# A change to a kernel

A Trainium2 kernel in Tile. Each change is traced through the code before it is run; then its result is given, and at the end why.

## The inputs

From the reference program:

~~~python
D_MODEL = 1024
BATCH = 1
SEQ = 2048
DEPTH = 1
DEC_BATCH = 8
DEC_SEQ = 4
PAST_LEN = 16384
PAGE_SIZE = 128
N_BRANCH = 4
BRANCH_W = D_MODEL // 2
CONV_W = 4
EPS = 1e-6
SSD_HEADDIM = 64
SSD_HEADS = BRANCH_W // SSD_HEADDIM
SSD_GROUPS = 2
SSD_RPG = SSD_HEADS // SSD_GROUPS
SSD_STATE = 64
SSD_CONV_CH = BRANCH_W + 2 * SSD_GROUPS * SSD_STATE
SSD_CHUNK = 128
S5_GROUP = 16
S5_GROUPS = BRANCH_W // S5_GROUP
S5_STATE = 64
ML_HEADS = 4
ML_HEADDIM = BRANCH_W // ML_HEADS
ML_CHUNK = 128
HG_HEADS = 4
HG_HEADDIM = BRANCH_W // HG_HEADS
HG_CHUNK = 64
IN_SPLITS = (BRANCH_W, SSD_CONV_CH, SSD_HEADS,
             BRANCH_W, BRANCH_W,
             BRANCH_W, BRANCH_W, BRANCH_W, ML_HEADS, ML_HEADS,
             BRANCH_W, BRANCH_W, BRANCH_W, BRANCH_W,
             N_BRANCH * D_MODEL)
D_IN = sum(IN_SPLITS)
kernel_name = "hybrid_ssd_s5_mlstm_hgrn2_decode_step"
F32 = jnp.float32
_first_inputs = setup_inputs
_narrow_inputs = setup_inputs
~~~

The reference program's inputs, by name, type and shape:

~~~text
x_prompt: float32 [1, 2048, 1024]
x_sample: float32 [8, 4, 1024]
state_ssd_conv: float32 [1, 8, 3, 768]
state_ssd: float32 [1, 8, 8, 64, 64]
state_s5_re: float32 [1, 8, 32, 64]
state_s5_im: float32 [1, 8, 32, 64]
state_mlstm_conv: float32 [1, 8, 3, 512]
state_mlstm_C: float32 [1, 8, 4, 128, 128]
state_mlstm_n: float32 [1, 8, 4, 128]
state_mlstm_m: float32 [1, 8, 4]
state_hgrn: float32 [1, 8, 4, 128, 128]
norm_w: float32 [1, 1024]
w_in: float32 [1, 1024, 10000]
ssd_conv_w: float32 [1, 4, 768]
ssd_conv_b: float32 [1, 768]
ssd_dt_bias: float32 [1, 8]
ssd_A_log: float32 [1, 8]
ssd_D: float32 [1, 8]
ssd_norm_w: float32 [1, 512]
s5_A_re: float32 [1, 32, 64]
s5_A_im: float32 [1, 32, 64]
s5_B_re: float32 [1, 32, 64, 16]
s5_B_im: float32 [1, 32, 64, 16]
s5_C_re: float32 [1, 32, 16, 64]
s5_C_im: float32 [1, 32, 16, 64]
s5_D: float32 [1, 512]
s5_log_dt: float32 [1, 32]
s5_glu_w: float32 [1, 512, 512]
ml_conv_w: float32 [1, 4, 512]
ml_conv_b: float32 [1, 512]
ml_wq: float32 [1, 4, 128, 128]
ml_wk: float32 [1, 4, 128, 128]
ml_wv: float32 [1, 4, 128, 128]
ml_i_bias: float32 [1, 4]
ml_f_bias: float32 [1, 4]
ml_norm_w: float32 [1, 512]
ml_skip: float32 [1, 512]
hg_lb_logits: float32 [1, 512]
hg_norm_w: float32 [1, 512]
w_branch: float32 [1, 4, 512, 1024]
w_out: float32 [1, 1024, 1024]
final_norm_w: float32 [1024]
~~~

## The kernel

This version passes the check below. Parts that the changes do not touch are left out, as marked.

~~~python
import math
from contextlib import ExitStack
import numpy as np
import concourse.bass as bass
import concourse.tile as tile
from concourse import mybir
F = mybir.dt.float32
FR = mybir.dt.float32r
BF = mybir.dt.bfloat16
I32 = mybir.dt.int32
AF = mybir.ActivationFunctionType
OP = mybir.AluOpType
AX = mybir.AxisListType
PSUM = bass.MemoryType.PSUM
P = 128
NTOK = 2048
NS = 32
NB = 4
TB = 512
TX = TB + NS
# ... lines 21 to 23 left out
WIDX = dict(xbc=0, u=6, gate=10, cx=14, cz=18, co=22, df=26, di=30, dq=34, dg=38, merge=42)
# ... lines 25 to 30 left out
class K:
# ... lines 32 to 45 left out
        self.tm = self.pool("tm", 1)
        self.cm = self.pool("cm", 1)
        self.mp = self.pool("mp", 1)
        self.sp = self.pool("sp", 1)
# ... lines 50 to 56 left out
        self.dq = getattr(nc, DQ)
# ... lines 58 to 61 left out
        self.tri = c[:, CO["tri"]:CO["tri"] + P]
        self.tris = c[0:NS, CO["tris"]:CO["tris"] + NS]
# ... lines 64 to 83 left out
        for _ in range(3):
# ... lines 85 to 88 left out
    def role(self, tag, name):
        return self.mp.tile([P, 645], F, tag="r" + tag, name=name, bufs=ROLES[tag])
    def psum(self, shape, name, dense=False):
        pool = self.pp if dense else self.pm
        t = pool.tile([P, 512], F, tag="pj" if dense else "mx", name=name)
        return t
# ... lines 95 to 125 left out
    def proj_tm(self, nb, src, evac, name, width=256):
# ... lines 127 to 133 left out
    def token_major(self, nb, w, xhi, xlo, name, width, ks=(0, 4, 8)):
# ... lines 135 to 151 left out
            xt = self.tm.tile([P, 1280], F, tag="tm", name=f"xt{nb}_{c}", bufs=TMB)[:, :1024]
# ... lines 153 to 162 left out
                xt = self.tm.tile([P, 1280], F, tag="tm", name=f"xt0_{c}", bufs=TMB)[:, :1024]
# ... lines 164 to 190 left out
    def load_x(self, nb):
        nc = self.nc
        rs = self.xrs
        rb = self.cm.tile([P, TX], F, tag="cm", name=f"rb{nb}", bufs=CMB)
# ... lines 195 to 200 left out
        for k in range(KT):
            xr = self.cm.tile([P, TX], F, tag="t2", name=f"xr{nb}_{k}", bufs=T2B)[:, :TB]
# ... lines 203 to 211 left out
    def small_gates(self, nb):
        nc = self.nc
        ncc = 5 if nb == 0 else 4
        G = self.G
        gt = self.cm.tile([P, TX], F, tag="t2", name=f"gt{nb}", bufs=T2B)
        e, z, z2 = [gt[:, 80 * u:80 * u + 80].rearrange("p (c n) -> p c n", n=16) for u in range(3)]
        fl = lambda t: t[:, :ncc].rearrange("p c n -> p (c n)")
        g2, e2, zz, zz2 = fl(G), fl(e), fl(z), fl(z2)
        nc.vector.scalar_tensor_tensor(e2, g2, -1.0, g2, op0=OP.mult, op1=OP.min)
        nc.scalar.activation(e2, e2, AF.Exp)
# ... lines 222 to 229 left out
        self.dt = self.sp.tile([P, 5, 8], F, tag="dt", name=f"dt{nb}", bufs=2)
# ... lines 231 to 256 left out
    def gates(self, nb, i, first, last):
        nc = self.nc
        if last:
            self.mhi = [self.cm.tile([P, TX], F, tag="cm", name=f"mhi{nb}_{m}", bufs=CMB).bitcast(FR) for m in range(8)]
            self.mlo = [self.role(t, f"mlo{nb}_{m}")[:, :TX].bitcast(FR)
                        for m, t in enumerate("aabcdeff")]
        wb = None
        for m in range(8):
# ... lines 265 to 270 left out
            for (o, n) in self.slices(nb):
                a = self.acc[m][:, o:o + n]
                if not first:
                    th = self.cm.tile([P, TX], F, tag="t2", name=f"gth_{nb}_{i}_{m}_{o}", bufs=T2B)[:, :n]
# ... lines 275 to 286 left out
                if last:
                    mh = self.mhi[m][:, o:o + n]
                    nc.scalar.mul(mh, a, 0.5)
# ... lines 290 to 292 left out
    def out(self, nb):
# ... lines 294 to 296 left out
        ss = self.sp.tile([P, 4, 5], F, tag="oss", name=f"oss{nb}", bufs=1)
# ... lines 298 to 302 left out
        for nq in range(4):
            r = self.tm.tile([P, 5, 256], F, tag="tm", name=f"res{nb}_{nq}", bufs=TMB)
            cs = slice(nq * 256, (nq + 1) * 256)
            if end and nq % 2 == 0:
                fnw = self.cm.tile([P, TX], F, tag="cm", name=f"fnw{nb}_{nq}", bufs=CMB)[:, :512]
                nc.sync.dma_start(fnw, self.i["fnw"][nq * 256:nq * 256 + 512].partition_broadcast(P))
            nc.sync.dma_start(r[:, 0:4], self.i["x"][nb * TB:(nb + 1) * TB, cs].rearrange("(c p) n -> p c n", p=P))
            if nb == 0:
                nc.sync.dma_start(r[:NS, 4], self.i["x"][NTOK:NTOK + NS, cs])
# ... lines 312 to 328 left out
        v = self.sp.tile([P, 5], F, tag="ov", name=f"ov{nb}", bufs=1)
        v2 = self.sp.tile([P, 5], F, tag="ov2", name=f"ov2{nb}", bufs=1)
# ... lines 331 to 336 left out
        nc.sync.dma_start(fnw, self.i["fnw"].partition_broadcast(P))
        for nq in range(4):
            cs = slice(nq * 256, (nq + 1) * 256)
            for (c, o, m) in ch:
                nc.vector.scalar_tensor_tensor(res[nq][:m, c], res[nq][:m, c], rs[:m, c:c + 1], fnw[:m, cs],
                                               op0=OP.mult, op1=OP.mult)
            nc.sync.dma_start(self.o["y"][nb * TB:(nb + 1) * TB, cs].rearrange("(c p) n -> p c n", p=P), res[nq][:, 0:4])
            if nb == 0:
                nc.sync.dma_start(self.o["y"][NTOK:NTOK + NS, cs], res[nq][:NS, 4])
    def out_end(self, nb, nq, c, m, ss, res, fw):
# ... lines 347 to 352 left out
        elif nq == 3 and c in (1, 3, 4):
            lo = c - 1 if c < 4 else 4
            v = self.sp.tile([P, 5], F, tag="ov", name=f"ov{nb}_{c}", bufs=1)[:, :c + 1 - lo]
# ... lines 356 to 359 left out
            for u in (0, 1, 3, 2):
                r = res[u]
                for d in range(lo, c + 1):
                    a, b = r[:m, d], rs[:, d - lo:d - lo + 1]
                    if u in (1, 2):
                        nc.scalar.mul(a, a, b)
# ... lines 366 to 378 left out
    def conv_tile(self, nb, widx, halo, hin, hout, w, b, name, dst=None):
        nc = self.nc
        raw = self.cm.tile([P, RW], F, tag="raw", name=f"raw_{name}_{nb}", bufs=2)
# ... lines 382 to 394 left out
        acc = self.cm.tile([P, TX], F, tag="cm", name=f"cv_{name}_{nb}", bufs=CMB)
# ... lines 396 to 404 left out
        th = self.cm.tile([P, TX], F, tag="t2", name=f"th_{name}_{nb}", bufs=T2B)
        nc.scalar.activation(th[:, :T], acc[:, :T], AF.Tanh, scale=0.5)
        if dst is None:
            dst = [(acc[:, :T], slice(0, P))]
# ... lines 409 to 411 left out
    def ssd_setup(self):
# ... lines 413 to 417 left out
        self.ssd_h = cp.tile([P, 256], F, name="ssd_h")
        nc.vector.memset(self.ssd_h, 0.0)
        self.negA = cp.tile([P, 8], F, name="negA")
        nc.scalar.activation(self.negA, self.rv[:, 16:24], AF.Exp)
# ... lines 422 to 424 left out
    def ssd_inproj(self, nb):
# ... lines 426 to 428 left out
        for j in range(6):
            dst = None
            if j == 5:
                self.CTm = [self.cm.tile([P, TX], F, tag="cm", name=f"CT{nb}_{g}", bufs=CMB) for g in range(2)]
                dst = []
                for g in range(2):
                    nc.gpsimd.memset(self.CTm[g][64 - 64 * g:128 - 64 * g, :T], 0.0)
                    dst.append((self.CTm[g][64 * g:64 * g + 64, :T], slice(64 * g, 64 * g + 64)))
# ... lines 437 to 440 left out
    def ssd_z(self, nb):
        nc = self.nc
        self.zs = []
        self.G = G = self.sp.tile([P, 5, 16], F, tag="G", name=f"G{nb}", bufs=2)
        if nb == 0:
            nc.vector.memset(G, 0.0)
        for q in range(2):
            zt = self.tm.tile([P, 5, 256], F, tag="tm", name=f"zs{nb}_{q}", bufs=TMB)
            def evac(ps, c, m, zt=zt, b=slice(8 * q, 8 * q + 8)):
                nc.scalar.activation(zt[:m, c], ps[:, :256], AF.Tanh, scale=0.5)
                nc.vector.scalar_tensor_tensor(zt[:m, c], zt[:m, c], 1.0, ps[:, :256], op0=OP.add, op1=OP.mult)
                nc.vector.tensor_tensor(G[:m, c, b], ps[:, 256:264], self.rv[:m, b], op=OP.add)
            self.proj_tm(nb, self.i["wz"][2 * q:2 * q + 2], evac, f"z{q}", 264)
            self.zs.append(zt)
            yield
        self.small_gates(nb)
        yield
    def ssd_core(self, nb, c, m):
# ... lines 459 to 473 stand in the diff
            nc.tensor.matmul(pc[:, g, :m], BT, CT[g], start=True, stop=True)
        nc.tensor.transpose(pc[:, 2], BT, self.ident)
        Bt = self.mp.tile([P, P], F, tag="ssdB", name=f"Bt{nm}", bufs=2)[:m]
        nc.scalar.copy(Bt, pc[:, 2])
        px = self.psum(None, f"px{nm}")[:m]
# ... lines 479 to 500 stand in the diff
        y = self.role("d", f"y{nm}")[:m, :512]
        hv = lambda t: t.rearrange("p (h d) -> p h d", h=8)
        nc.vector.tensor_tensor(hv(y), hv(yo), self.ea[:m, c].unsqueeze(2).to_broadcast([m, 8, 64]), op=OP.mult)
        nc.vector.tensor_tensor(y, y, yi, op=OP.add)
        nc.gpsimd.tensor_tensor(y, xs, y, op=OP.add)
        for q in range(2):
            qs = slice(q * 256, (q + 1) * 256)
            nc.gpsimd.tensor_tensor(self.zs[q][:m, c], y[:, qs], self.zs[q][:m, c], op=OP.mult)
            nc.scalar.activation(xs[:, qs], self.zs[q][:m, c], AF.Square, accum_out=self.yss[:m, q, c:c + 1])
    def ssd_mix(self, nb):
        nc = self.nc
        ncc = 5 if nb == 0 else 4
        self.a_all = self.sp.tile([P, 5, 8], F, tag="a_all", name=f"a_all{nb}", bufs=1)
        self.dtq = self.sp.tile([P, 5, 8], F, tag="dtq", name=f"dtq{nb}", bufs=1)
        nc.vector.tensor_tensor(self.a_all[:, :ncc], self.dt[:, :ncc],
                                self.negA.unsqueeze(1).to_broadcast([P, ncc, 8]), op=OP.mult)
        nc.vector.tensor_scalar(self.dtq[:, :ncc], self.dt[:, :ncc], 0.125, None, op0=OP.mult)
        fl = lambda t: t.rearrange("p c h -> p (c h)")
        self.ea = self.sp.tile([P, 5, 8], F, tag="ea", name=f"ea{nb}", bufs=1)
        self.nac = self.sp.tile([P, 5, 8], F, tag="nac", name=f"nac{nb}", bufs=1)
        dec = self.sp.tile([P, 4, 4], F, tag="dec", name=f"dec{nb}", bufs=1)
        self.arow = [self.dp.tile([32, P], F, tag="arow", name=f"arow{nb}", bufs=2)]
        rows = self.cm.tile([P, TX], F, tag="t2", name=f"ssdr{nb}", bufs=T2B)
        pe = self.psum(None, f"pea{nb}")
        nc.tensor.matmul(pe[:, 0:32], self.tri, fl(self.a_all[:, 0:4]), start=True, stop=True)
        nc.tensor.matmul(pe[:, 32:64], self.ones, fl(self.a_all[:, 0:4]), start=True, stop=True)
        nc.scalar.activation(fl(self.ea[:, 0:4]), pe[:, 0:32], AF.Exp)
        for g in range(2):
# ... lines 529 to 534 stand in the diff
        if nb == 0:
            self.arow.append(self.dp.tile([8, NS], F, name="arows"))
            nc.tensor.matmul(pe[:NS, 64:72], self.tris, self.a_all[:NS, 4], start=True, stop=True)
            nc.scalar.activation(self.ea[:NS, 4], pe[:NS, 64:72], AF.Exp)
            nc.vector.tensor_scalar(self.nac[:NS, 4], pe[:NS, 64:72], -1.0, None, op0=OP.mult)
            nc.tensor.transpose(pe[:8, 256:256 + NS], self.nac[:NS, 4], self.ident[:NS, :NS])
            nc.scalar.mul(rows[:8, P:P + NS], pe[:8, 256:256 + NS], -1.0)
            self.dq.dma_start(self.arow[1], rows[:8, P:P + NS])
        self.yss = self.sp.tile([P, 2, 5], F, tag="yss", name=f"yss{nb}", bufs=1)
# ... lines 544 to 562 stand in the diff
        v = self.sp.tile([P, 5], F, tag="yv", name=f"yv{nb}", bufs=1)
        nc.vector.tensor_tensor(v[:, :ncc], self.yss[:, 0, :ncc], self.yss[:, 1, :ncc], op=OP.add)
        nc.vector.tensor_scalar(v[:, :ncc], v[:, :ncc], 1.0 / 512, 4 * EPS, op0=OP.mult, op1=OP.add)
        rs = self.rsqrt(v[:, :ncc], "yr")
        for (c, o, m) in self.chunks(nb):
            for q in range(2):
                nc.scalar.mul(self.zs[q][:m, c], self.zs[q][:m, c], rs[:m, c:c + 1])
        for j in range(4):
            yt = self.zs[j // 2][:, :, (j % 2) * P:(j % 2 + 1) * P]
            hi, lo = self.new_y(nb, 0, j)
            pt = self.psum(None, f"ypt{nb}_{j}")
            for c in range(4):
                nc.tensor.transpose(pt[:, c * P:(c + 1) * P], yt[:, c], self.ident)
            self.split(hi[:, :TB], lo[:, :TB], pt, self.cvec("snw", j))
            if nb == 0:
                pt = self.psum(None, f"ypts{nb}_{j}")
                nc.tensor.transpose(pt[:, :NS], yt[:NS, 4], self.ident[:NS, :NS])
# ... lines 580 to 585 left out
            self.split(hi[:, :T], lo[:, :T], t[:, :T], scale)
    def split(self, hi, lo, src, scale):
        nc = self.nc
        nc.scalar.mul(hi, src, scale)
        nc.vector.scalar_tensor_tensor(lo, src, scale, hi.bitcast(F), op0=OP.mult, op1=OP.subtract)
    def ssd_sample(self, nb):
        nc = self.nc
        a = self.a_all[:NS, 4]
        hh = [self.yp.tile([P, TX], F, tag="yh" if u < 2 else "yl", name=f"ssd_h0{u}", bufs=YB)[:, :512]
              .rearrange("p (b n) -> p b n", b=2) for u in range(4)]
        for u in range(4):
            nc.sync.dma_start(hh[u], self.i["ssd"][:, 2 * u:2 * u + 2])
            nc.gpsimd.tensor_scalar(hh[u], hh[u], 0.5, None, op0=OP.mult)
        tmp = self.cm.tile([P, TX], F, tag="t2", name="ssd_tmp", bufs=T2B)
        am = tmp[:NS, 0:64].rearrange("p (b h) -> p b h", b=8)
        nc.vector.tensor_tensor(am, a.unsqueeze(1).to_broadcast([NS, 8, 8]),
                                self.msb.unsqueeze(2).to_broadcast([NS, 8, 8]), op=OP.mult)
# ... lines 603 to 615 stand in the diff
        Bm = []
        for u in range(2):
            Bm.append(self.role("f", f"Bm{u}")[:NS, :512].rearrange("p (h t) -> p h t", h=4))
            nc.vector.tensor_tensor(Bm[u], Bt.unsqueeze(1).to_broadcast([NS, 4, P]),
                                    self.msb[:, 4 * u:4 * u + 4].unsqueeze(2).to_broadcast([NS, 4, P]), op=OP.mult)
        yo = self.psum(None, "yos")[:NS]
        for g in range(2):
            gs = slice(g * 64, (g + 1) * 64)
            cs = slice(g * 256, (g + 1) * 256)
            for b in range(8):
                nc.tensor.matmul(yo[:, cs], Cm[:, g, b], hh[b // 2][:, b % 2], start=(b == 0), stop=(b == 7))
        self.ssd_y(nb, 4, NS, yi, yo, xs)
        for b in range(8):
            hv = hh[b // 2][:, b % 2].rearrange("p (r d) -> p r d", r=4)
            nc.vector.tensor_tensor(hv, hv, dec[:, b].unsqueeze(2).to_broadcast([P, 4, 64]), op=OP.mult)
        for b2 in range(4):
            st = self.psum(None, f"sts{b2}").rearrange("p (b n) -> p b n", b=2)
            for b in range(2):
                for g in range(2):
                    gs = slice(g * 64, (g + 1) * 64)
                    nc.tensor.matmul(st[gs, b], Bm[b2 // 2][:, (b2 % 2) * 2 + b, gs], xde[:, g * 256:(g + 1) * 256],
                                     start=True, stop=True)
            nc.vector.tensor_tensor(hh[b2], hh[b2], st, op=OP.add)
# ... lines 639 to 641 left out
    def ssd_final(self):
        nc = self.nc
        h = self.role("b", "ssdhf")[:, :256]
        nc.vector.tensor_scalar(h, self.ssd_h, 2.0, None, op0=OP.mult)
        nc.sync.dma_start(self.o["p_ssd"], h)
        nc.sync.dma_start(self.o["p_ssd_conv"], self.ssd_halo)
    def hg_setup(self):
        nc, cp = self.nc, self.cp
        self.S = [cp.tile([P, P], F, name=f"hgS{h}") for h in range(4)]
        for h in range(4):
            nc.gpsimd.memset(self.S[h], 0.0)
# ... lines 653 to 656 left out
        nc.scalar.activation(e, e, AF.Exp)
# ... lines 658 to 668 left out
    def silu2(self, nb, widx, name):
        nc = self.nc
        t = self.cm.tile([P, TX], F, tag="cm", name=f"{name}_{nb}", bufs=CMB)
# ... lines 672 to 676 left out
    def tm_copy(self, nb, widx, name):
        t = self.tm.tile([P, 5, 256], F, tag="tm", name=f"{name}_{nb}", bufs=TMB)
        self.proj_tm(nb, self.i["win"][widx:widx + 2], lambda ps, c, m: self.nc.scalar.copy(t[:m, c], ps), name)
        return t
    def hg_head(self, nb, h):
        nc = self.nc
        if h % 2 == 0:
            self.hv = self.tm_copy(nb, WIDX["di"] + h, f"hv{h}")
            yield
        v = self.hv[:, :, (h % 2) * P:(h % 2 + 1) * P]
        T = TX if nb == 0 else TB
        nm = f"{nb}_{h}"
        f = self.cm.tile([P, TX], F, tag="cm", name=f"hf{nm}", bufs=CMB)
        k0 = self.cm.tile([P, TX], F, tag="cm", name=f"hk0{nm}", bufs=CMB)
        def evac(ps, o, n):
            th = self.cm.tile([P, TX], F, tag="t2", name=f"hth{nm}_{o}", bufs=T2B)[:, :n]
# ... lines 693 to 698 left out
        q = self.silu2(nb, WIDX["dq"] + h, f"hq{h}")
        qC = self.cm.tile([P, TX], F, tag="cm", name=f"hqc{nm}", bufs=CMB)
        nc.vector.tensor_tensor(qC[:, :T], q[:, :T], f[:, :T], op=OP.mult)
        X1 = self.role(HXR, f"hx{nm}")
        kR = self.cm.tile([P, TX], F, tag="cm", name=f"hk{nm}", bufs=CMB)
# ... lines 704 to 710 left out
        Cn = self.role("c", f"hC{nm}")
# ... lines 712 to 714 left out
        gs = self.silu2(nb, WIDX["dg"] + h, f"hgs{h}")
        yield
        c4 = lambda t: t[:, :512].rearrange("p (c t) -> p c t", c=4)
        att = c4(self.role("a", f"hatt{nm}"))
        atts = None
        if nb == 0:
            atts = self.sp.tile([NS, NS], F, tag="atts", name=f"hatts{h}", bufs=2)
        pa = self.psum(None, f"hpa{nm}_d")
        for c in range(4):
            cs = slice(c * P, (c + 1) * P)
            nc.tensor.matmul(pa[:, cs], k0[:, cs], q[:, cs], start=True, stop=True)
        mk = self.cst[:, CO["lvl"]:CO["lvl"] + P]
        nc.vector.tensor_tensor(att, c4(pa), mk.unsqueeze(1).to_broadcast([P, 4, P]), op=OP.mult)
# ... lines 728 to 731 left out
        for l in range(1, 7):
            m = 1 << l
            pa = self.psum(None, f"hpa{nm}_{l}")
            if l == 1:
                for c in range(4):
                    cs = slice(c * P, (c + 1) * P)
                    nc.tensor.matmul(pa[:, cs], kR[:, cs], X1[:, cs], start=True, stop=True)
# ... lines 739 to 743 left out
                for (at, ps, w) in todo:
# ... lines 745 to 752 left out
                    bc = lambda t: t.unsqueeze(1).to_broadcast([w, n4[0], n4[1], 2])
                    nc.vector.copy_predicated(av[:, :, :, 1::2], bc(mkd), pv[:, :, :, 0:2])
                    nc.vector.copy_predicated(av[:, :, :, 2:4], bc(mku), pv[:, :, :, 2:4])
            elif m <= 16:
# ... lines 757 to 764 left out
                nc.vector.copy_predicated(av, mk.rearrange("p (b m) -> p b m", m=m).unsqueeze(1)
# ... lines 766 to 793 left out
        krt = c4(self.role("b", f"hkrt{nm}"))
# ... lines 795 to 797 left out
        S = self.S[h]
        for c in range(4):
            nc.tensor.matmul(pd[:, c], krt[:, c], v[:, c], start=True, stop=True)
        for c in range(4):
            nc.tensor.matmul(po[:, c], att[:, c], v[:, c], start=True, stop=False)
            nc.tensor.matmul(po[:, c], qC[:, c * P:(c + 1) * P], S, start=False, stop=True)
            nc.vector.scalar_tensor_tensor(S, S, C[:, co + c:co + c + 1], pd[:, c], op0=OP.mult, op1=OP.add)
        ncc = 5 if nb == 0 else 4
        on = self.role("e", f"hon{nm}").rearrange("p (c t) -> p c t", c=5)[:, :, 0:P]
        ss = self.sp.tile([P, 5], F, tag="hss", name=f"hss{nm}", bufs=2)
# ... lines 808 to 814 left out
        vv = self.sp.tile([P, 5], F, tag="hvv", name=f"hvv{nm}", bufs=2)
        nc.vector.tensor_scalar(vv[:, :ncc], ss[:, :ncc], 1.0 / P, EPS * 4 * P, op0=OP.mult, op1=OP.add)
        rs = self.rsqrt(vv[:, :ncc], "hr")
        nc.vector.tensor_tensor(on[:, 0:4], po, rs[:, 0:4].unsqueeze(2).to_broadcast([P, 4, P]), op=OP.mult)
# ... lines 819 to 822 left out
        nc.vector.scalar_tensor_tensor(gs[:, :TB], pt, nw, gs[:, :TB], op0=OP.mult, op1=OP.mult)
        if nb == 0:
            nc.scalar.mul(on[:NS, 4], pos, rs[:NS, 4:5])
            pt = self.psum(None, f"hpts{nm}")
            nc.tensor.transpose(pt[:, :NS], on[:NS, 4], self.ident[:NS, :NS])
            nc.vector.scalar_tensor_tensor(gs[:, TB:TX], pt[:, :NS], nw, gs[:, TB:TX], op0=OP.mult, op1=OP.mult)
        self.yt.setdefault(3, ([], 0.5))[0].append(gs)
    def hg_sample(self, nb, h, v, atts, kR, qC, C4):
        nc = self.nc
        S0 = self.tm.tile([P, 1280], F, tag="tm", name=f"hS0{h}", bufs=TMB)[:, :1024].rearrange("p (b v) -> p b v", b=8)
        nc.sync.dma_start(S0, self.i["hgrn"][:, h])
        qk = self.role("d", f"hqm{h}")
        qm = qk[:, :256].rearrange("p (b t) -> p b t", b=8)
        nc.vector.tensor_tensor(qm, qC[:, TB:TX].unsqueeze(1).to_broadcast([P, 8, NS]), self.mbt, op=OP.mult)
# ... lines 837 to 844 left out
        nc.vector.tensor_tensor(S0, S0, C4.unsqueeze(2).to_broadcast([P, 8, P]), op=OP.mult)
        for u in range(2):
            pd = self.psum(None, f"hpds{h}_{u}").rearrange("p (b v) -> p b v", b=4)
            us = slice(4 * u, 4 * u + 4)
            vm = self.role("f", f"hvm{h}_{u}")[:NS, :512].rearrange("p (b t) -> p b t", b=4)
            nc.vector.tensor_tensor(vm, v[:NS, 4].unsqueeze(1).to_broadcast([NS, 4, P]),
                                    self.msb[:, us].unsqueeze(2).to_broadcast([NS, 4, P]), op=OP.mult)
# ... lines 852 to 855 left out
    def hg_final(self):
        for h in range(4):
            self.nc.sync.dma_start(self.o["p_hgrn"][:, h], self.S[h])
    def ml_setup(self):
# ... lines 860 to 869 left out
        self.m0 = cp.tile([4, 8], F, name="m0")
        nc.sync.dma_start(self.m0, self.i["ml_m"])
        self.n0 = cp.tile([P, 4, 8], F, name="n0")
        nc.sync.dma_start(self.n0, self.i["ml_n"])
        ng = cp.tile([P, P + NS], F, name="neg")
        nc.sync.dma_start(ng, self.i["neg"])
        self.neg, self.negs = ng[:, :P], ng[:NS, P:]
        self.mlM = [self.dp.tile([P, P], F, name=f"mlM{h}") for h in range(4)]
        for h in range(4):
            wt = self.cm.tile([P, TX], F, tag="t2", name=f"mlwt{h}", bufs=T2B)[:, :2 * P]
# ... lines 880 to 882 left out
            m = self.cm.tile([P, TX], F, tag="t2", name=f"mlMs{h}", bufs=T2B)[:, :P]
# ... lines 884 to 887 left out
    def ml_rows(self, nb):
        nc = self.nc
        T = TX if nb == 0 else TB
        row = lambda n: self.cm.tile([P, TX], F, tag="cm", name=f"{n}{nb}", bufs=CMB)
# ... lines 892 to 904 left out
        for c in range(4):
            cs = slice(c * P, (c + 1) * P)
            nc.vector.tensor_tensor_scan(b[:, cs], self.ones[0:4], lf[:, cs], 0.0, OP.mult, OP.add)
        if nb == 0:
            sv = lambda t: t[:, TB:TX].rearrange("p (b t) -> p b t", b=8)
            l3, i3, b3, m3 = sv(lf), sv(ir), sv(b), sv(mr)
# ... lines 911 to 940 left out
        pc = self.psum(None, f"mlcs{nb}")
# ... lines 942 to 953 left out
    def ml_head(self, nb, h):
# ... lines 955 to 957 left out
            self.so = self.tm.tile([P, 5, 256], F, tag="tm", name=f"so{h}_{nb}", bufs=TMB)
# ... lines 959 to 963 left out
        nm = f"{nb}_{h}"
# ... lines 965 to 971 left out
        xs = raw[:, 3 + TB:].rearrange("p (b t) -> p b t", b=8)[:, :, 3:7]
# ... lines 973 to 975 left out
        q = self.cm.tile([P, TX], F, tag="cm", name=f"mq{nm}", bufs=CMB)
# ... lines 977 to 994 left out
        nc.gpsimd.tensor_tensor(W, W, self.neg.unsqueeze(1).to_broadcast([P, 4, P]), op=OP.add)
# ... lines 996 to 1000 left out
        for c in range(4):
            cs = slice(c * P, (c + 1) * P)
# ... lines 1003 to 1027 left out
        st = self.sp.tile([P, 5, 6], F, tag="mlst", name=f"mlst{nm}", bufs=2)
# ... lines 1029 to 1031 left out
        for (lo, hi, m) in [(0, 4, P)] + ([(4, 5, NS)] if nb == 0 else []):
# ... lines 1033 to 1037 left out
            hv = nd[:m, lo:hi, 0:128]
# ... lines 1039 to 1047 left out
        for (c, o, m) in self.chunks(nb):
            hv = nd[:m, c, 0:128]
# ... lines 1050 to 1060 left out
    def ml_sample(self, h, w, xc, xs, nd, KS):
        nc = self.nc
        ss = slice(TB, TX)
        C0 = self.tm.tile([P, 1280], F, tag="tm", name=f"mC0{h}", bufs=TMB)[:, :1032].rearrange("p (b v) -> p b v", b=8)
# ... lines 1065 to 1082 left out
        nc.vector.tensor_tensor(W, W, self.negs, op=OP.add)
        nc.scalar.activation(W, W, AF.Exp, bias=self.mlc[:NS, 4, 0, h:h + 1])
# ... lines 1085 to 1093 left out
        nc.vector.tensor_tensor(qm, q.unsqueeze(1).to_broadcast([P, 8, NS]), self.mbt, op=OP.mult)
# ... lines 1095 to 1101 left out
        cs = self.mcs[:, 16 + h * 8:24 + h * 8]
        nc.vector.tensor_tensor(C0, C0, cs.unsqueeze(2).to_broadcast([P, 8, 129]), op=OP.mult)
# ... lines 1104 to 1116 left out
    def ml_final(self):
        nc = self.nc
        for h in range(4):
            wk = self.mp.tile([P, 3, P], F, tag="mlw", name=f"mlwf{h}", bufs=2)[:, 0]
            nc.sync.dma_start(wk, self.i["mlw"][h, :, 1])
            pc = self.psum(None, f"mlCf{h}")[:, :129]
# ... lines 1123 to 1144 left out
        nc.vector.tensor_tensor(x, p, ni.bitcast(F), op=OP.mult)
# ... lines 1146 to 1180 left out
        tt(cs, b, cq, op=OP.mult)
        tt(u, a, sq, op=OP.mult)
        tt(cs, cs, u, op=OP.subtract)
    def cmul(self, outr, outi, xr, xi, yr, yi, shape):
# ... lines 1185 to 1190 left out
        t1, t2 = f(self.s5t[0]), f(self.s5t[1])
        nc.vector.tensor_tensor(t1, xi, yi, op=OP.mult)
        nc.gpsimd.tensor_tensor(t2, xi, yr, op=OP.mult)
        nc.vector.tensor_tensor(outr, xr, yr, op=OP.mult)
        nc.gpsimd.tensor_tensor(outi, xr, yi, op=OP.mult)
        nc.vector.tensor_tensor(outr, outr, t1, op=OP.subtract)
        nc.vector.tensor_tensor(outi, outi, t2, op=OP.add)
    def s5_setup(self):
# ... lines 1199 to 1206 left out
        tile = lambda n: self.cm.tile([P, TX], F, tag="cm", name=n, bufs=CMB)
# ... lines 1208 to 1222 left out
        sn, cs = t16("sn"), t16("cs")
        self.sincos(th, sn, cs)
        ar, ai = t16("ar"), t16("ai")
        tt(ar, mag, cs, op=OP.mult)
# ... lines 1227 to 1271 left out
        for _ in range(3):
# ... lines 1273 to 1283 left out
        for hf in range(2):
            ct, st, nt = [tile(f"s5{n}{hf}")[:, :512].rearrange("p (g k) -> p g k", g=8) for n in ("cos", "sin", "neg")]
# ... lines 1286 to 1308 left out
        Bt = v4(tile("s5Bt"))
# ... lines 1310 to 1318 left out
        for q in range(4):
            gs = slice(4 * q, 4 * q + 4)
# ... lines 1321 to 1323 left out
            cx = lambda t: t[:, gs].unsqueeze(3).to_broadcast(sh)
            jx = lambda t: t[:, gs].unsqueeze(2).to_broadcast(sh)
            XB = [gcj(big("s5Xr")), gcj(big("s5Xi"))]
            self.cmul(*XB, cx(Bt[:, 0]), cx(Bt[:, 1]), jx(dn[0]), jx(dn[1]), sh)
# ... lines 1328 to 1340 left out
            nc.gpsimd.tensor_tensor(Dm.rearrange("p (g c) -> p g c", c=16), Db[:, 8 * q:8 * q + 8],
                                    self.ident[:, 7::8].unsqueeze(1).to_broadcast([P, 8, 16]), op=OP.mult)
# ... lines 1343 to 1349 left out
            for j2 in range(2):
# ... lines 1351 to 1355 left out
                for j in range(4):
                    for h in range(2):
                        jj = 4 * j2 + j
                        nc.scalar.mul(gcj(T[h])[:, :, :, jj], pt[:, j, 4 * h:4 * h + 4], self.mrow[:, jj:jj + 1])
# ... lines 1360 to 1363 left out
            nc.scalar.mul(LC[1], LC[1], -1.0)
# ... lines 1365 to 1369 left out
    def s5_inproj(self, nb):
# ... lines 1371 to 1374 left out
        if nb == 0:
            self.us = [[dram(f"us{v}", q, 8) for v in range(2)] for q in range(4)]
            self.gs = [dram("gs", q, 8) for q in range(4)]
        rows = lambda t: t.rearrange("g (c j) k -> (g c) (j k)", j=8)
        for q in range(4):
            ut = self.cm.tile([P, TX], F, tag="cm", name=f"s5u{nb}_{q}", bufs=CMB)
            if nb == 0:
                us = self.cm.tile([P, TX], F, tag="t2", name=f"s5us{q}", bufs=T2B)[:, :128]
# ... lines 1383 to 1392 left out
            self.dq.dma_start(rows(self.ud[q]), ut[:, :TB])
            if nb == 0:
                for v in range(2):
                    self.dq.dma_start(rows(self.us[q][v]), us[:, 64 * v:64 * v + 64])
            yield
    def s5_quarter(self, nb, q):
        nc = self.nc
        tt = nc.vector.tensor_tensor
        nm = f"{nb}_{q}"
        samp = nb == 0
        n = 72 if samp else 64
        o = 8 - (n - 64)
        chunked = lambda t: t.rearrange("g r k -> r g k")
        U = self.role("a", f"s5U{nm}")[:, :640].rearrange("p (g k) -> p g k", g=8)
        self.dq.dma_start(U[:, :, 8:72], chunked(self.ud[q]))
        if samp:
            for v in range(2):
                self.dq.dma_start(U[:, :, 72 * v:72 * v + 8], chunked(self.us[q][v]))
        big = lambda nme: self.tm.tile([P, 1280], F, tag="tm", name=f"{nme}{nm}", bufs=TMB)[:, :1024]
        LB = big("s5b")
        self.dq.dma_start(LB, self.dLB[q])
        LB = LB.rearrange("p (g m) -> p g m", g=8)
        tab = big("s5t")
        self.dq.dma_start(tab, self.dTab[q])
        gp = [slice(0, 4), slice(4, 8)] if samp else [slice(0, 8)]
        E = []
        for i, gs in enumerate(gp):
            w = gs.stop - gs.start
            E.append(self.psum(None, f"s5E{nm}_{i}")[:, :w * n].rearrange("p (g k) -> p g k", g=w))
            for g in range(w):
                nc.tensor.matmul(E[i][:, g], LB[:, gs.start + g], U[:, gs.start + g, 8:8 + n], start=True, stop=True)
# ... lines 1424 to 1426 left out
        half = [(slice(0, 64), slice(64, 128)), (slice(64, 128), slice(0, 64))]
        r8 = self.r8[:, 8 * q:8 * q + 8]
        rho = t8(self.role("c", f"s5r{nm}"))
        nc.gpsimd.tensor_copy(rho[:, :, 1:64], r8.unsqueeze(2).to_broadcast([P, 8, 63]))
        nc.gpsimd.memset(rho[:, :, 0:1], 0.0)
        Fs = t8(self.role("b", f"s5F{nm}"))
        Bv = t8(self.role("d", f"s5B{nm}"))
        for i, gs in enumerate(gp):
            for (a, b) in half:
                tt(Bv[a, gs], E[i][b, :, 0:64], sinb[b, gs], op=OP.mult)
            tt(Fs[:, gs], E[i][:, :, 0:64], cosb[:, gs], op=OP.mult)
# ... lines 1438 to 1440 left out
        inj = self.sp.tile([P, 8], F, tag="s5inj", name=f"s5inj{nm}", bufs=2)
        tt(inj, hc, r8, op=OP.mult)
        tt(Fs[:, :, 0], Fs[:, :, 0], inj, op=OP.add)
        Gs = t8(self.role("f", f"s5G{nm}"))
        fl = lambda t: t.rearrange("p g k -> p (g k)")
        nc.vector.tensor_tensor_scan(fl(Gs), fl(rho), fl(Fs), 0.0, OP.mult, OP.add)
        H = self.role("f", f"s5H{nm}")[:, :584].rearrange("p (g k) -> p g k", g=8)
        if samp:
            self.dq.dma_start(H[:, :, 0:8], self.i["s5h"][:, 8 * q:8 * q + 8])
# ... lines 1450 to 1455 left out
        if samp:
            hn = self.sp.tile([P, 8, 8], F, tag="s5hn", name=f"s5hn{q}", bufs=1)
            hs = self.sp.tile([P, 8, 8], F, tag="s5hs", name=f"s5hs{q}", bufs=1)
            for (a, b) in half:
                self.dq.dma_start(hs[a], self.i["s5h"][b, 8 * q:8 * q + 8])
            a4 = [self.a4[:, v, 8 * q:8 * q + 8].unsqueeze(2).to_broadcast([P, 8, 8]) for v in range(2)]
            tt(hs, hs, a4[1], op=OP.mult)
            tt(hn, H[:, :, 0:8], a4[0], op=OP.mult)
            tt(hn, hn, hs, op=OP.add)
            for i, gs in enumerate(gp):
                tt(hn[:, gs], hn[:, gs], E[i][:, :, 64:72], op=OP.add)
            self.dq.dma_start(self.o["s_s5"][:, 8 * q:8 * q + 8], hn)
        yield
        Tz = big("s5T")
        self.dq.dma_start(Tz, self.dT[q])
        Tz = Tz.rearrange("p (g m) -> p g m", g=8)
        LC = big("s5c")
        self.dq.dma_start(LC, self.dLC[q])
        LC = LC.rearrange("p (g m) -> p g m", g=8)
        gt = self.role("e", f"s5g{nm}")[:, :576].rearrange("p (g k) -> p g k", g=8)
        for i in range(2):
            gs = slice(4 * i, 4 * i + 4)
# ... lines 1478 to 1482 left out
            th = self.cm.tile([P, TX], F, tag="t2", name=f"s5th{nm}_{i}", bufs=T2B)[:, :4 * n] \
# ... lines 1484 to 1488 left out
            nc.vector.scalar_tensor_tensor(gt[:, gs, o:72], th, 1.0, py, op0=OP.add, op1=OP.mult)
        self.dq.dma_start(chunked(self.gd[q]), gt[:, :, 8:72])
        if samp:
            self.dq.dma_start(chunked(self.gs[q]), gt[:, :, 0:8])
    def s5_out(self, nb):
        nc = self.nc
        T = TX if nb == 0 else TB
        m1, gh, gl = [], [], []
        self.yt[1] = (m1, 0.125)
# ... lines 1498 to 1501 left out
        for q in range(4):
            g = self.cm.tile([P, TX], F, tag="t2", name=f"s5gr{nb}_{q}", bufs=T2B)
            self.dq.dma_start(g[:, :TB], self.gd[q].rearrange("g (c j) k -> (g c) (j k)", j=8))
            if nb == 0:
                self.dq.dma_start(g[:, TB:TX], self.gs[q].rearrange("g (c j) k -> (g c) (j k)", j=8)[:, 0:NS])
            hi = self.cm.tile([P, TX], F, tag="cm", name=f"s5gh{nb}_{q}", bufs=CMB).bitcast(FR)
            if q % 2 == 0:
                los = self.tm.tile([P, 1280], F, tag="tm", name=f"s5gl{nb}_{q}", bufs=TMB).bitcast(FR)
# ... lines 1510 to 1514 left out
            gs = self.silu2(nb, WIDX["gate"] + q, f"s5gs{q}")
            nc.vector.tensor_tensor(nat(gs), nat(gs), pv(g), op=OP.mult)
            if nb == 0:
                nc.vector.tensor_tensor(nats(gs), nats(gs), pvs(g), op=OP.mult)
            m1.append(gs)
            yield
        for m in range(4):
# ... lines 1522 to 1525 left out
            th = self.cm.tile([P, TX], F, tag="t2", name=f"s5sg{nb}_{m}", bufs=T2B)
# ... lines 1527 to 1534 left out
            nc.vector.scalar_tensor_tensor(nat(m1[m]), pv(th), 1.0, nat(m1[m]), op0=OP.add, op1=OP.mult)
            if nb == 0:
                nc.vector.scalar_tensor_tensor(nats(m1[m]), pvs(th), 1.0, nats(m1[m]), op0=OP.add, op1=OP.mult)
# ... lines 1538 to 1544 left out
    def main(self):
# ... lines 1546 to 1548 left out
        for nb in range(self.nblocks):
            self.y, self.yt = {}, {}
            more = nb + 1 < self.nblocks
            run = dict(z=self.ssd_z(nb), x=self.ssd_inproj(nb), u=self.s5_inproj(nb), S=self.ssd_mix(nb),
                       o=self.s5_out(nb), M=self.merge_first(nb, 0), O=self.out(nb), P=prev, w=self.s5_setup(),
# ... lines 1554 to 1561 left out
            for step in steps(ORDER0 if nb == 0 else ORDER):
                if step == "f3" and not more:
                    self.finals()
                if step in once:
                    once[step]()
                else:
                    next(run[step], None)
            prev = run["O"]
        for _ in prev:
            pass
    def finals(self):
        self.ssd_final()
        self.hg_final()
        self.ml_final()
        self.s5_final()
def steps(order):
    for s in order.split():
# ... lines 1579 to 1591 stand in the diff
CMB = 13
T2B = 3
ROLES = dict(a=2, b=1, c=1, d=1, e=1, f=2)
YB = 4
WRB = 3
WHB = 3
LOD = 640
PPB = 3
HXR = "f"
def consts():
    c = np.zeros((P, NCO), np.float32)
    r = np.arange(P)
    c[:, 0:128] = np.eye(P)
    c[:, CO["tri"]:CO["tri"] + P] = r[:, None] <= r[None, :]
    c[:, CO["lvl"]:CO["lvl"] + P] = r[:, None] == r[None, :] - r[None, :] % 2
    for l in range(1, 5):
        n = 1 << l
# ... lines 1609 to 1614 left out
    c[:NS, CO["tris"]:CO["tris"] + NS] = same & (q[:, None] <= q[None, :])
# ... lines 1616 to 1636 left out
def layout(d):
# ... lines 1638 to 1659 left out
    o["neg"] = neg_consts()
# ... lines 1661 to 1665 left out
    st = lambda a: np.moveaxis(pair(a), 0, 2).reshape((P, 16) + a.shape[2:])
    ldt = np.broadcast_to(g["s5_log_dt"][0][:, None], (32, 64))
    o["s5p"] = np.concatenate([st(g["s5_A_re"][0]), st(g["s5_A_im"][0]), st(ldt)], 1)
    o["s5B"] = np.stack([st(g["s5_B_re"][0]), st(g["s5_B_im"][0])], 1)
    o["s5C"] = np.stack([st(g["s5_C_re"][0].transpose(0, 2, 1)), st(g["s5_C_im"][0].transpose(0, 2, 1))], 1)
# ... lines 1671 to 1724 left out
~~~

## The check

Each version is built for the chip and then run in the instruction-level simulator with its race detector on. The run must end, and the outputs must be finite and agree with the reference within bounds. A version can fail by a data race, a semaphore race, a deadlock, NaN or inf, wrong values, a read of memory that it has not written, or a refusal by the build. The simulator fills memory that was never written with NaN and refuses most reads of bytes that still belong to an earlier tile. Tile gives a tile its slot at its first write; tiles of one tag take their slots in the order in which the code first writes them, while other ready work may be reordered; a deadlock over slots is found when the kernel is built.

## Change 1, to the kernel above

~~~diff
--- before.py
+++ after.py
@@ -459,15 +459,16 @@
         nc = self.nc
         samp = m == NS
         o = c * P
-        neg = self.negs if samp else self.neg
         nm = f"{nb}_{c}"
-        D = self.tm.tile([P, 1280], F, tag="tm", name=f"D{nm}", bufs=TMB)[:m, :8 * m]
-        self.dq.dma_start(D, self.arow[c // 4][8 * (c % 4):8 * (c % 4) + 8]
-                          .rearrange("h t -> (h t)").partition_broadcast(m))
-        D = D.rearrange("p (h t) -> p h t", h=8)
-        nc.gpsimd.tensor_tensor(D, D, neg.unsqueeze(1).to_broadcast([m, 8, m]), op=OP.add)
-        for h in range(8):
-            nc.scalar.activation(D[:, h], D[:, h], AF.Exp, bias=self.nac[:m, c, h:h + 1])
+        D = [self.cm.tile([P, TX], F, tag="cm", name=f"D{nm}_{g}", bufs=CMB)[:m, :4 * m] for g in range(2)]
+        for g in range(2):
+            r = 8 * (c % 4) + 4 * g
+            self.dq.dma_start(D[g], self.arow[c // 4][r:r + 4].rearrange("h t -> (h t)").partition_broadcast(m))
+            D[g] = D[g].rearrange("p (h t) -> p h t", h=4)
+            for h in range(4):
+                nc.vector.tensor_scalar(D[g][:, h], D[g][:, h], self.nac[:m, c, 4 * g + h:4 * g + h + 1], 0.0,
+                                        op0=OP.add, op1=OP.min)
+            nc.scalar.activation(D[g], D[g], AF.Exp)
         pc = self.psum(None, f"pc{nm}").rearrange("p (r t) -> p r t", r=4)[:m]
         BT, CT = self.xbc[4][:, o:o + m], [t[:, o:o + m] for t in self.CTm]
         for g in range(2):
@@ -479,22 +480,41 @@
         for j in range(4):
             nc.tensor.transpose(px[:, j * P:(j + 1) * P], self.xbc[j][:, o:o + m], self.ident)
         hv = lambda t: t.rearrange("p (h d) -> p h d", h=8)
+        mul = lambda e, out, v: e.tensor_tensor(hv(out), hv(px), v.unsqueeze(2).to_broadcast([m, 8, 64]), op=OP.mult)
+        xdt = self.role("be"[c % 2], f"xdt{nm}")[:m, :512]
+        mul(nc.vector, xdt, self.dtq[:m, c])
+        tri = self.tris if samp else self.tri
+        cb = self.cm.tile([P, TX], F, tag="t2", name=f"cb{nm}", bufs=T2B)[:m, :2 * m].rearrange("p (g t) -> p g t", g=2)
+        nc.vector.tensor_tensor(cb, pc[:, 0:2, :m], tri.unsqueeze(1).to_broadcast([m, 2, m]), op=OP.mult)
+        for g in range(2):
+            nc.vector.tensor_tensor(D[g], D[g], cb[:, g:g + 1].to_broadcast([m, 4, m]), op=OP.mult)
+        xde = self.role("cf"[c % 2], f"xde{nm}")[:m, :512]
+        mul(nc.vector, xde, self.dte[:m, c])
         xs = self.role("a", f"xs{nm}")[:m, :512]
         nc.scalar.copy(xs, px)
-        xdt = self.role("b", f"xdt{nm}")[:m, :512]
-        nc.vector.tensor_tensor(hv(xdt), hv(xs), self.dtq[:m, c].unsqueeze(2).to_broadcast([m, 8, 64]), op=OP.mult)
         nc.gpsimd.tensor_tensor(hv(xs), hv(xs), self.Dh[:m].unsqueeze(2).to_broadcast([m, 8, 64]), op=OP.mult)
-        xde = self.role("c", f"xde{nm}")[:m, :512]
-        te = self.te_s if samp else D[:, :, 127]
-        nc.vector.tensor_tensor(hv(xde), hv(xdt), te.unsqueeze(2).to_broadcast([m, 8, 64]), op=OP.mult)
-        for g in range(2):
-            Dg = D[:, 4 * g:4 * g + 4]
-            nc.vector.tensor_tensor(Dg, Dg, pc[:, g:g + 1, :m].to_broadcast([m, 4, m]), op=OP.mult)
-        yi = self.psum(None, f"yi{nm}")[:m]
+        return D, xdt, xs, xde, Bt, CT
+    def ssd_intra(self, nb, c, m, D, xdt):
+        nc = self.nc
+        yi = self.psum(None, f"yi{nb}_{c}")[:m]
         for h in range(8):
             hs = slice(h * 64, (h + 1) * 64)
-            nc.tensor.matmul(yi[:, hs], D[:, h], xdt[:, hs], start=True, stop=True)
-        return yi, xs, xde, Bt, CT
+            nc.tensor.matmul(yi[:, hs], D[h // 4][:, h % 4], xdt[:, hs], start=True, stop=True)
+        return yi
+    def ssd_chunk(self, nb, c, dec, D, xdt, xs, xde, Bt, CT):
+        nc = self.nc
+        yo = self.psum(None, f"yo{nb}_{c}")
+        st = self.psum(None, f"st{nb}_{c}")
+        yi = self.ssd_intra(nb, c, P, D, xdt)
+        for g in range(2):
+            gs = slice(g * 64, (g + 1) * 64)
+            cs = slice(g * 256, (g + 1) * 256)
+            nc.tensor.matmul(yo[:, cs], CT[g], self.ssd_h, start=True, stop=True)
+            nc.tensor.matmul(st[gs, 0:256], Bt[:, gs], xde[:, cs], start=True, stop=True)
+        self.ssd_y(nb, c, P, yi, yo, xs)
+        hv = self.ssd_h.rearrange("p (r d) -> p r d", r=4)
+        nc.vector.tensor_tensor(hv, hv, dec[:, c].unsqueeze(2).to_broadcast([P, 4, 64]), op=OP.mult)
+        nc.vector.tensor_tensor(self.ssd_h, self.ssd_h, st[:, 0:256], op=OP.add)
     def ssd_y(self, nb, c, m, yi, yo, xs):
         nc = self.nc
         nm = f"{nb}_{c}"
@@ -529,6 +549,10 @@
             gs = slice(g * 64, (g + 1) * 64)
             nc.scalar.activation(dec[gs], pe[gs, 32:64].rearrange("p (c h) -> p c h", h=8)[:, :, 4 * g:4 * g + 4], AF.Exp)
         nc.vector.tensor_scalar(fl(self.nac[:, 0:4]), pe[:, 0:32], -1.0, None, op0=OP.mult)
+        self.dte = self.sp.tile([P, 5, 8], F, tag="dte", name=f"dte{nb}", bufs=1)
+        nc.vector.tensor_tensor(fl(self.dte[:, 0:4]), fl(self.nac[:, 0:4]), pe[:, 32:64], op=OP.add)
+        nc.scalar.activation(fl(self.dte[:, 0:4]), fl(self.dte[:, 0:4]), AF.Exp)
+        nc.vector.tensor_tensor(self.dte[:, 0:4], self.dte[:, 0:4], self.dtq[:, 0:4], op=OP.mult)
         nc.tensor.transpose(pe[:32, 128:256], fl(self.nac[:, 0:4]), self.ident)
         nc.scalar.mul(rows[:32, 0:P], pe[:32, 128:256], -1.0)
         self.dq.dma_start(self.arow[0], rows[:32, 0:P])
@@ -544,19 +568,12 @@
         if nb == 0:
             nc.vector.memset(self.yss, 1.0)
         yield
-        for c in range(4):
-            yi, xs, xde, Bt, CT = self.ssd_core(nb, c, P)
-            yo = self.psum(None, f"yo{nb}_{c}")
-            st = self.psum(None, f"st{nb}_{c}")
-            for g in range(2):
-                gs = slice(g * 64, (g + 1) * 64)
-                cs = slice(g * 256, (g + 1) * 256)
-                nc.tensor.matmul(yo[:, cs], CT[g], self.ssd_h, start=True, stop=True)
-                nc.tensor.matmul(st[gs, 0:256], Bt[:, gs], xde[:, cs], start=True, stop=True)
-            self.ssd_y(nb, c, P, yi, yo, xs)
-            hv = self.ssd_h.rearrange("p (r d) -> p r d", r=4)
-            nc.vector.tensor_tensor(hv, hv, dec[:, c].unsqueeze(2).to_broadcast([P, 4, 64]), op=OP.mult)
-            nc.vector.tensor_tensor(self.ssd_h, self.ssd_h, st[:, 0:256], op=OP.add)
+        core = {}
+        for c in (0, 1, -1, 2, -2, 3, -3, -4):
+            if c >= 0:
+                core[c] = self.ssd_core(nb, c, P)
+            else:
+                self.ssd_chunk(nb, -1 - c, dec, *core.pop(-1 - c))
             yield
         if nb == 0:
             self.ssd_sample(nb)
@@ -603,13 +620,14 @@
         pe = self.psum(None, "peas")
         nc.tensor.matmul(pe[:NS, 8:16], self.ustrs, a, start=True, stop=True)
         nc.tensor.matmul(pe[:, 64:128], self.ones[:NS], am.rearrange("p b h -> p (b h)"), start=True, stop=True)
-        self.te_s = self.sp.tile([NS, 8], F, tag="te_s", name="te_s", bufs=1)
-        nc.scalar.activation(self.te_s, pe[:NS, 8:16], AF.Exp)
+        nc.scalar.activation(self.dte[:NS, 4], pe[:NS, 8:16], AF.Exp)
+        nc.vector.tensor_tensor(self.dte[:NS, 4], self.dte[:NS, 4], self.dtq[:NS, 4], op=OP.mult)
         dec = tmp[:, 64:96].rearrange("p (b h) -> p b h", b=8)
         for g in range(2):
             gs = slice(g * 64, (g + 1) * 64)
             nc.scalar.activation(dec[gs], pe[gs, 64:128].rearrange("p (b h) -> p b h", b=8)[:, :, 4 * g:4 * g + 4], AF.Exp)
-        yi, xs, xde, Bt, CT = self.ssd_core(nb, 4, NS)
+        D, xdt, xs, xde, Bt, CT = self.ssd_core(nb, 4, NS)
+        yi = self.ssd_intra(nb, 4, NS, D, xdt)
         Cm = self.role("b", "Cm")[:, :512].rearrange("p (g b t) -> p g b t", g=2, b=8)
         for g in range(2):
             nc.vector.tensor_tensor(Cm[:, g], CT[g].unsqueeze(1).to_broadcast([P, 8, NS]), self.mbt, op=OP.mult)
@@ -1579,13 +1597,8 @@
         name, n = (s.split("*") + ["1"])[:2]
         for _ in range(int(n)):
             yield name
-ORDER0 = ("z*2 i x*3 z w u x*3 u*2 S u S*3 w S*2 w*7 q2*2 q0 M q0*2 M*2 q1 M*5 q1 g0*8 q1 q2 q3 o q3*2 o*6 r "
-          "m0*2 o m1*2 f1 m0*2 m1 m0*2 g1*2 m1*2 m2 m3 m2*2 g1 m2*2 g1*2 m2 h0 h1 h0 m3*2 g1 m3 g1 h0 g1 h1 "
-          "h0*3 m3 h1 f2 h1 g2 h1 g2*3 h0 g2 h1 g2 h2*6 h3*4 g2 h2 h3 g2 h3 f3 g3*8 O*2 s l*4 O l O l*3 O")
-ORDER = ("u x u z q0*2 x u q0 z q1*2 M z u x*3 q2*2 x q1 M*2 q3*3 M S M*2 q2 S M S*4 o r M m0 o m0 m1 m0*2 o "
-         "m0 g0 m1 g0*2 m1 m0 g0 h0 m1 g0*3 o m1 m2 m3 m2 o m2 g0 m2 o*3 f1 m2 m3 g1 m2 h1 g1*3 m3*2 g1*4 h0 s "
-         "m3 f2 h0*2 g2 h1 h0*2 h1*2 g2 h0 h1 g2 h1 h2*4 h3*2 h2 g2*2 h2 h3*2 h2 g2*2 h3 g2 h3 f3 g3*8 O l*4 O "
-         "l*4 O*3")
+ORDER0 = ('z*2 i x*3 z w u x*3 u*2 w S u S*6 w S*4 w*6 q2*2 q0 M q0*2 M*2 q1 M*5 q1 g0*8 q1 q2 q3 o q3*2 o*6 r m0*2 o m1*2 f1 m0*2 m1 m0*2 g1*2 m1*2 m2 m3 m2*2 g1 m2*2 g1*2 m2 h0 h1 h0 m3*2 g1 m3 g1 h0 g1 h1 h0*3 m3 h1 f2 h1 g2 h1 g2*3 h0 g2 h1 g2 h2*6 h3*4 g2 h2 h3 g2 h3 f3 g3*8 O*2 s l*4 O l O l*3 O')
+ORDER = ('u x u z q0*2 x u q0 z q1*2 M z u x*3 q2*2 x q1 M*2 q3*3 M S M*2 q2 S*2 M S*7 o r M m0 o m0 m1 m0*2 o m0 g0 m1 g0*2 m1 m0 g0 h0 m1 g0*3 o m1 m2 m3 m2 o m2 g0 m2 o*3 f1 m2 m3 g1 m2 h1 g1*3 m3*2 g1*4 h0 s m3 f2 h0*2 g2 h1 h0*2 h1*2 g2 h0 h1 g2 h1 h2*4 h3*2 h2 g2*2 h2 h3*2 h2 g2*2 h3 g2 h3 f3 g3*8 O l*4 O l*4 O*3')
 WW = 1056
 DQ = "sync"
 TMB = 4
~~~

### Trace

1. The diff, hunk by hunk.
   - `ssd_core`: `D` changes from one `tm` tile to two `cm` tiles. The `neg` add becomes a clamp plus a product with `tri`/`tris`.
   - `ssd_core`, second half: `xdt` takes role b or e, `xde` takes role c or f, and both are made from PSUM `px`. `cb` is a new `t2` tile.
   - New `ssd_intra` and `ssd_chunk` hold the matmuls and the state update.
   - `ssd_mix`: new `self.dte`, tag `dte`, [P,5,8]. The chunk loop becomes `(0, 1, -1, 2, -2, 3, -3, -4)`.
   - `ssd_sample`: `te_s` is replaced by `self.dte[:NS, 4]`.
   - `ORDER0` and `ORDER` have more S steps, and `w` is moved.

2. Is the decay matrix the same? `arow` holds the cumulative sum cs_t and `nac` holds -cs_s. The old entry was exp(cs_t - cs_s + neg). The new one is exp(min(cs_t - cs_s, 0)), times `pc * tri`. `tri` is `r[:, None] <= r[None, :]`, so s <= t keeps 1. `negA` is an Exp result, with its sign in left-out lines; the decaying form means that for s <= t in one sequence the difference is at most 0 and the clamp changes nothing. For s > t the clamp bounds the exponential at 1 and the mask gives 0, so no inf times 0 appears. For samples, `tris` is `same & (q <= q)`, which removes other sequences as well. Values agree.

3. Shapes of `D`. Chunk 0, g=0: r=0, rows 0 to 3, 4*128 = 512 columns of TX = 544. Chunk 2, g=1: r=20, rows 20 to 23. Chunk 3, g=1: r=28, rows 28 to 31 of 32. Sample, c=4: `arow[1]`, r=0 and 4, rows up to 7 of 8, 4*32 = 128 columns. The list entry is rebound to the 3-D view only after its DMA is issued. The bias index `4 * g + h` covers 0 to 7. `D[h // 4][:, h % 4]` in `ssd_intra` picks the same head. All in range.

4. Is `dte` equal to the old end decay? Old: `D[:, :, 127]` = exp(cs_127 - cs_s), times `xdt`. New: `nac + pe[:, 32:64]`, where the `ones` matmul gives the chunk total, which is cs_127; then Exp, then times `dtq`. The layout c*8+h is used on both sides. `pe` columns 32:64 were written by the second matmul above, and `nac` on the line just before. The sample row is written in `ssd_sample` before `ssd_core(nb, 4, NS)` reads `self.dte[:m, c]` for m=32, so partitions 0 to 31 are covered. Every byte read has a writer.

5. Are the operands legal? `mul(nc.vector, ...)` has one PSUM input, `px`, and an SBUF scalar view. `cb` has `pc` in PSUM and `tri` in SBUF. The `dte` add has `nac` in SBUF and `pe` in PSUM. The Trainium skill's PSUM page allows a VectorE instruction one PSUM tensor input, and each has only one. The GpSimd product works on `xs`, which `nc.scalar.copy` brought to SBUF. VectorE and ScalarE both read `px`; a same-bank overlap would collide, but these are tracked accesses to one tile, which Tile serializes by bank. All new pairs of SBUF inputs start at partition 0.

6. Do the role slots survive two live cores? core0: xdt b, xde c, xs a. core1: xdt e, xde f, xs the second a. chunk0 consumes core0. core2: b, c, a again. chunk1 frees e and f, then core3 takes them, then chunk2 and chunk3 run. At most two cores are open. `ssdB` has bufs=2 and is used the same way. `y` uses d inside one chunk. In the sample, c=4 gives b and c; `ssd_intra` reads `xdt` in b before `Cm` is written to b, and `Bm` takes the two f slots while `xde` is in c. No wait points at later work.

7. Does PSUM run into a cycle? `ssd_core` takes `pc` then `px`, and both are fully read inside it. `ssd_chunk` first writes `yi`, then `yo` and `st`, since slots come at the first write. Three are live, as before the change. Each matmul in `yo`, `yi` and `st` is start and stop in one, so a cleared written-bit harms no open sum. State order holds as well: `yo` reads `ssd_h` before the decay product, and chunk c+1 reads it after the add.

8. Does `cm` (13 slots) run out? Five `xbc` tiles and two `CTm` are held through the sample, which is 7. Two open cores add 4, making 11. In `ORDER` the step between core1 and chunk0 is one M. No further holder shows there.

9. In `ORDER0`, `S*6` ends after core3, with D2 and D3 both held, and then `w` runs. Could `w` take three or more `cm` tiles, wait for D2, and block chunk2 behind its own PSUM tile? `s5_setup` takes `cm` through `tile(...)`, for example `cos`, `sin` and `neg`, but where its yields fall and what it keeps is left out. The danger is real in form, but the printed lines do not establish a cycle. Against it, the old order also ran `w` among S steps, with 7 held.

10. Step counts. `w`: old 1+1+7 = 9, new 1+1+1+6 = 9. S needs one prelude, eight loop parts and one tail, which is 10. `ORDER` has 1+2+7 = 10. `ORDER0` has 1+6+4 = 11, and the extra call is absorbed by `next(run[step], None)`. The y tiles therefore exist before `o`, `r` and later M.

11. `t2` with 3 slots: `rows` is done after the `arow` DMAs. In the sample, `tmp` stays live for `dec` while `cb` takes a second slot, so one remains. `dte` adds 160 bytes per partition of data and `te_s` leaves, while `D` moves inside existing tags. Space is not in question.

12. Weighing. Arithmetic, coverage, legality and role rotation all close. The riskiest new access is the `D` pair in `cm`, held over a `w` step in `ORDER0`; the count 7 + 4 = 11 of 13 covers the printed holders, and only the unprinted keep of `s5_setup` could turn it into a slot deadlock. The forecast is that the version passes, with a build-time deadlock as the main alternative.

Verdict before the run: it passes the check (chance of passing: 77 in 100).

### Result

The version passed the check.

## Why change 1 passed

A near version produced NaN or inf:

~~~text
NonfiniteError: dt.float32@D2_2_1_18157_set+256:[[544, 128], [1, 128]]_acted has 147 nonfinite elements, 0.897216796875%
~~~

From that version to this one:

~~~diff
--- before.py
+++ after.py
@@ -467,5 +467,7 @@
             D[g] = D[g].rearrange("p (h t) -> p h t", h=4)
             for h in range(4):
-                nc.scalar.activation(D[g][:, h], D[g][:, h], AF.Exp, bias=self.nac[:m, c, 4 * g + h:4 * g + h + 1])
+                nc.vector.tensor_scalar(D[g][:, h], D[g][:, h], self.nac[:m, c, 4 * g + h:4 * g + h + 1], 0.0,
+                                        op0=OP.add, op1=OP.min)
+            nc.scalar.activation(D[g], D[g], AF.Exp)
         pc = self.psum(None, f"pc{nm}").rearrange("p (r t) -> p r t", r=4)[:m]
         BT, CT = self.xbc[4][:, o:o + m], [t[:, o:o + m] for t in self.CTm]
@@ -486,6 +488,5 @@
         nc.vector.tensor_tensor(cb, pc[:, 0:2, :m], tri.unsqueeze(1).to_broadcast([m, 2, m]), op=OP.mult)
         for g in range(2):
-            nc.vector.scalar_tensor_tensor(D[g], D[g], 1.0, cb[:, g:g + 1].to_broadcast([m, 4, m]),
-                                           op0=OP.min, op1=OP.mult)
+            nc.vector.tensor_tensor(D[g], D[g], cb[:, g:g + 1].to_broadcast([m, 4, m]), op=OP.mult)
         xde = self.role("cf"[c % 2], f"xde{nm}")[:m, :512]
         mul(nc.vector, xde, self.dte[:m, c])
~~~

The easiest place to break is the exponential. `D` holds cs_t from `arow` plus -cs_s from `nac`. With `neg` gone, nothing makes entries with s > t small, and there the difference is positive and can be large. The line with `op0=OP.add, op1=OP.min` and operand 0.0 caps each sum at 0, so `nc.scalar.activation(D[g], D[g], AF.Exp)` gives at most 1. `cb`, made with `tri`, then zeroes those entries. For s <= t in one sequence the difference is not positive, so the cap changes nothing there.

The near version took `AF.Exp` of the raw sum and applied `op0=OP.min` with 1.0 only afterwards, together with the mask product. Its message names a `D2_2_1` tile, so block 2, chunk 2, group 1, and a result marked `_acted`. Offset 256 with 128 columns is head 2 of that tile, the slice `D[g][:, h]` that the near version's `AF.Exp` writes. 147 of 128 × 128 = 16384 is 0.897 percent, which fits one head's slice. That min would have turned inf into 1, but the check refuses a nonfinite value on the way. The deciding rule comes from the check's text and the message. In the first kernel, adding `neg` before `AF.Exp` gave the protection.

The rest holds in the code: `dte` is written before each read, and roles b/e and c/f match two open cores.

The trace in hindsight. The forecast was right. Step 2 decided it: it placed the cap before the exponential and the mask after, and so excluded inf. Recounted: 512 and 128 columns, 9 `w` steps, 10 and 11 `S` steps, 160 bytes, 7 + 4 = 11 of 13. Step 9 left a slot deadlock open because the yields of `s5_setup` are left out; the pass settles that the build finds none. Step 8's count of other `cm` holders and step 10's extra `S` call also rested partly on left-out lines. Step 5's ordering of the two `px` readers raised no complaint in the simulator; on a chip it is not run.

To carry over. When a causal mask moves from before an exponential to after it, check that the argument is capped before the exponential. A cap on the result comes too late for a check that refuses nonfinite intermediates.
